# A change to a kernel

A Trainium2 kernel in raw Bass. Each change is traced through the code before it is run; then its result is given, and at the end why.

## The inputs

From the reference program:

~~~python
D_MODEL = 1024
BATCH = 1
SEQ = 512
DEPTH = 1
N_META = 16
HEAD_DIM = 64
SB_HEADS = D_MODEL // (2 * HEAD_DIM)
RW_HEADS = D_MODEL // (2 * HEAD_DIM)
SB_WIDTH = SB_HEADS * HEAD_DIM
RW_WIDTH = RW_HEADS * HEAD_DIM
DECAY_LORA = 64
AAA_LORA = 64
GATE_LORA = 128
RW_SHIFT_WIDTH = 3 * RW_WIDTH + DECAY_LORA + AAA_LORA + GATE_LORA
P_IN = 3 * SB_WIDTH + RW_SHIFT_WIDTH + 2 * D_MODEL
D_FF = -(-8 * D_MODEL // (3 * 256)) * 256
Q_BLOCK = 128
RMS_EPS = 1e-6
GN_EPS = 64e-5
kernel_name = 'hybrid_stickbreak_rwkv7_block'
_drawn_inputs = setup_inputs
def setup_inputs(seed: int = 0) -> dict:
    key = jax.random.key(seed)
    ks = jax.random.split(key, 26)
    nrm = lambda k, shape, s: jax.random.normal(k, shape, jnp.float32) * s
    L = DEPTH
    return {
        'x': nrm(ks[0], (BATCH, SEQ, D_MODEL), 1.0),
        'meta_tokens': nrm(ks[1], (N_META, D_MODEL), 1.0),
        'norm_mix_pre': 1.0 + nrm(ks[2], (L, D_MODEL), 0.05),
        'norm_mix_post': 1.0 + nrm(ks[3], (L, D_MODEL), 0.05),
        'w_in': nrm(ks[4], (L, D_MODEL, P_IN), D_MODEL ** -0.5),
        'rw_shift_mu': jax.random.uniform(ks[5], (L, RW_SHIFT_WIDTH), jnp.float32),
        'rw_decay_up': nrm(ks[6], (L, DECAY_LORA, RW_WIDTH), 0.5 * DECAY_LORA ** -0.5),
        'rw_decay_base': jax.random.uniform(ks[7], (L, RW_WIDTH), jnp.float32, -6.0, -1.0),
        'rw_aaa_up': nrm(ks[8], (L, AAA_LORA, RW_WIDTH), AAA_LORA ** -0.5),
        'rw_aaa_base': nrm(ks[9], (L, RW_WIDTH), 0.1),
        'rw_gate_up': nrm(ks[10], (L, GATE_LORA, RW_WIDTH), GATE_LORA ** -0.5),
        'rw_k_k': 0.85 + nrm(ks[11], (L, RW_WIDTH), 0.1),
        'rw_k_a': 1.0 + nrm(ks[12], (L, RW_WIDTH), 0.1),
        'rw_r_k': nrm(ks[13], (L, RW_HEADS, HEAD_DIM), 0.1),
        'rw_ln_gain': 1.0 + nrm(ks[14], (L, RW_WIDTH), 0.05),
        'rw_ln_bias': nrm(ks[15], (L, RW_WIDTH), 0.02),
        'w_branch_sb': nrm(ks[16], (L, SB_WIDTH, D_MODEL), SB_WIDTH ** -0.5),
        'w_branch_rw': nrm(ks[17], (L, RW_WIDTH, D_MODEL), RW_WIDTH ** -0.5),
        'w_out': nrm(ks[18], (L, D_MODEL, D_MODEL), D_MODEL ** -0.5),
        'norm_ffn_pre': 1.0 + nrm(ks[19], (L, D_MODEL), 0.05),
        'norm_ffn_post': 1.0 + nrm(ks[20], (L, D_MODEL), 0.05),
        'w_ffn_gate': nrm(ks[21], (L, D_MODEL, D_FF), D_MODEL ** -0.5),
        'w_ffn_up': nrm(ks[22], (L, D_MODEL, D_FF), D_MODEL ** -0.5),
        'w_ffn_down': nrm(ks[23], (L, D_FF, D_MODEL), D_FF ** -0.5),
    }
def setup_inputs(seed=0):
    import zlib
    import numpy as np
    out = dict(_drawn_inputs(seed))
    spreads = {}
    factors = {'rw_decay_up': 5.002, 'rw_aaa_base': 2.815, 'rw_ln_bias': 5.548}
    for name, (base, spread) in spreads.items():
        noise = np.random.default_rng([zlib.crc32(name.encode()), seed]).standard_normal(out[name].shape)
        drawn = base * np.exp(spread * noise) if base else spread * noise
        out[name] = __import__('jax').numpy.asarray(drawn.astype(out[name].dtype))
    for name, factor in factors.items():
        out[name] = (out[name] * factor).astype(out[name].dtype)
    return out
~~~

## The kernel

This version passes the check below. Parts that the changes do not touch are left out, as marked.

~~~python
from contextlib import ExitStack
import concourse.bass as bass
from concourse import mybir
F32 = mybir.dt.float32
F32R = mybir.dt.float32r
U8 = mybir.dt.uint8
ALU = mybir.AluOpType
ACT = mybir.ActivationFunctionType
P = 128
D = 1024
SEQ = 512
META = 16
T = META + SEQ
HALF = T // 2
KT = D // P
HD = 64
PAIRS = 4
C = 64
PAD = C - META
NC_ = 1 + SEQ // C
TP = NC_ * C
LEVELS = 6
DFF = 2816
FT = DFF // P
QB = SEQ // P
RMS_EPS = 1e-6
GN_EPS = 64e-5
DEC = 0.6065306597126334
BIG_Z = 40.0
N_ZERO = 13
HIDDEN = -1e30
SQ, SK, SV, RR, RK, RV, XWA, XG, GSB, GRW = 0, 4, 8, 12, 16, 20, 24, 25, 26, 34
V_MU, V_DB, V_AB, V_KK, V_KA, V_RK, V_LG, V_LB = 0, 14, 18, 22, 26, 30, 34, 38
NVEC = 42
K_ID, K_TRI, K_CTRI, K_BLK, K_BDS, K_LE, K_ST, K_RST = 0, 128, 256, 384, 512, 640, 704, 768
NK = K_RST + T
B_X, B_XT, B_BD = 0, LEVELS * C, 2 * LEVELS * C
NB = 4 * LEVELS * C
RAW = 4
SPL = 2
ORDER = [("xwa", XWA, 0), ("xg", XG, 0)]
# ... lines 42 to 44 left out
N_IN = len(ORDER)
AHEAD = 3
MERGE = []
for _j in range(KT + AHEAD):
# ... lines 49 to 52 left out
U_MIX = N_IN
U_OUT = U_MIX + 3 * KT
U_FFN = U_OUT + KT
U_DOWN = U_FFN + 2 * FT
N_UNITS = U_DOWN + FT
N_FFN_LOOP = 2 * FT // RAW
assert U_FFN % SPL == 0 and 2 * FT % RAW == 0 and RAW % SPL == 0
PREP_PE = ["decay", "aaa", "norm", "bonus"]
PREP_ACT = ["sig", "aaa", "ksq", "inc", "inv", "exc", "rnorm"]
PREP_DVE = ["csum", "csum_x", "max", "recip", "kk", "kkn", "a", "bneg", "b", "k_a", "kmod", "rk", "bonus"]
PREP_POOL = ["chunk", "r", "k"]
INV_ITEMS = {"B": ([], [], [], ["b0", "b1"]),
             "A": (["A"], [], ["aab", "xt0", "xtb0", "arb"], ["ix", "ixt", "ixtb"]),
             "AT": (["AT"], [], ["x0"], [])}
for _j in range(1, LEVELS):
    INV_ITEMS[f"W{_j}"] = ([f"W{_j}"], [f"w{_j}", f"wb0_{_j}", f"wb1_{_j}"], [], [])
    INV_ITEMS[f"X{_j}"] = ([f"X{_j}", f"Y{_j}"], [], [f"x{_j}", f"xt{_j}", f"xtb{_j}"], [])
INV_ITEMS[f"X{LEVELS - 1}"] = ([f"Y{LEVELS - 1}"], [], [f"xtb{LEVELS - 1}"], [])
SEQ_ITEMS = {"K": ([], [], [], ["k0", "k1", "a0", "a1", "kh", "bh"]),
             "F": (["F", "T0"], ["bh0", "bh1"], ["aak", "ark"], []),
             "T": (["T1", "T2"], ["kh0", "kh1"], ["vs0", "vs1", "vb0", "vb1"], []),
             "Z": (["Z"], ["z"], [], []),
             "SA": (["SA"], ["sa"], ["decay"], ["sab0", "sab1"]),
             "S": (["S", "OUT"], ["out"], ["s"], ["sb0", "sb1"])}
ATT_ITEMS = {**{f"Q{_j}": ([f"Q{_j}"], [f"z{_j}"], [], [f"m{_j}"] if _j < 4 else []) for _j in range(5)},
# ... lines 78 to 83 left out
ITEMS = {"inv": INV_ITEMS, "seq": SEQ_ITEMS, "att": ATT_ITEMS}
POST_PE = ["mean0", "mean1", "var0", "var1", "gate0", "gate1"]
POST_ACT = ["sq0", "sq1", "sqrt0", "sqrt1", "hi0", "hi1"]
POST_DVE = ["centre0", "centre1", "var0", "recip0", "var1", "recip1"] + \
# ... lines 88 to 91 left out
TAIL_FFN = ["silu", "act", "hi", "lo"]
TAIL_2 = [f"{s}{b}" for b in range(QB) for s in ("ms", "rec")] + \
         [f"{s}{b}" for b in range(QB) for s in ("z", "res")]
FFN_AT = len(TAIL_1)
LAST_AT = FFN_AT + FT * len(TAIL_FFN)
def after(steps, n, step):
    return n * len(steps) + steps.index(step) + 1
def mixing_order():
# ... lines 100 to 105 left out
    inverse = ["A", "AT"] + [f"{s}{j}" for j in range(1, LEVELS) for s in ("W", "X")]
    half = len(inverse) // 2
# ... lines 108 to 110 left out
    for r in range(rounds):
        seq = []
        for c in range(NC_):
            for at, item in ((6, "K"), (8, "F"), (9, "T"), (10, "Z"), (12, "SA"), (13, "S")):
                if r == half * c + at:
# ... lines 116 to 126 left out
MIXING = mixing_order()
MIX_PE, MIX_ACT, MIX_DVE, MIX_POOL = (
    [(kind, n, step) for kind, n, item in MIXING for step in ITEMS[kind][item][e]] for e in range(4))
def upto(steps, kind, n, step):
    return steps.index((kind, n, step)) + 1
def build(nc, x, meta, w_in, w_sb, w_rw, w_out, w_g, w_u, w_d, decay_up, aaa_up, gate_up,
          vecs, g_mix_pre, g_mix_post, g_ffn_pre, g_ffn_post, kf, kb, out):
    with ExitStack() as ctx:
        def sem(name):
            return ctx.enter_context(nc.semaphore(name))
        base = (nc.sbuf_base + 31) // 32 * 32
        end = nc.sbuf_usable_end
        cursor = [base]
        def sb(name, shape, dt=F32):
            size = 1
            for n in shape[1:]:
                size *= n
            size *= 1 if dt == U8 else 4
            t = nc.alloc_sbuf_tensor_at(name, shape, dt, offset=cursor[0])
            cursor[0] += (size + 31) // 32 * 32
            assert cursor[0] <= end, (name, cursor[0], end)
            return t
# ... lines 149 to 155 left out
        consts = sb("consts", [P, NK])
        bytes_ = sb("byte_masks", [P, NB], U8)
# ... lines 158 to 160 left out
        ident = consts[:, K_ID:K_ID + P]
# ... lines 162 to 166 left out
        st_id = consts[:, K_ST:K_ST + C]
# ... lines 168 to 178 left out
        bt = sb("b_t", [P, PAIRS, TP])
        kt = sb("k_t", [P, PAIRS, TP])
        vv = sb("v_t", [P, PAIRS, TP])
        sg = sb("sig_xg", [P, T])
        bonus = sb("bonus", [P, PAIRS, SEQ])
        pc = sb("p_chunk", [P, PAIRS, NC_])
# ... lines 185 to 189 left out
        vrow = sb("vec_rows", [NVEC, P])
        lora = sb("lora", [P, 512])
        cursor[0] = mix_at
# ... lines 193 to 211 left out
        cursor[0] = mix_at
        def bd(name):
            return sb(name, [P, PAIRS, P])
        def st(name):
            return sb(name, [P, PAIRS, C])
        b_bd = bd("b_bd")
        xt_bd = [bd(f"xt_bd{i}") for i in range(3)]
        arb = [st(f"arb{i}") for i in range(3)]
        xt_st = [st(f"xt_st{i}") for i in range(2)]
        w_st = [st(f"w_st{i}") for i in range(2)]
        w_bd = [bd(f"w_bd{i}") for i in range(2)]
        x_st1 = st("x_st1")
        a_bd, k_bd, aak_bd, bh_bd, kh_bd, v_bd, sa_bd, s_bd = (
            bd(n) for n in ("a_bd", "k_bd", "aak_bd", "bh_bd", "kh_bd", "v_bd", "sa_bd", "s_bd"))
        ark = st("ark")
        s_st = st("s_st")
        NS = 1280 + SEQ
        zs0 = sb("scores0", [P, NS])
        sp_ = sb("softplus", [P, NS])
        cursor[0] = raw_at + 2 * 4 * 1024
        aab_bd = [bd(f"aab_bd{i}") for i in range(2)]
        cursor[0] = split_at[1]
        zs = [zs0, sb("scores1", [P, NS])]
        x_st = [st("x_st0"), x_st1]
        cursor[0] = mix_at
# ... lines 237 to 241 left out
        cursor[0] = kv_at
        osb_hi = sb("osb_hi", [P, PAIRS, SEQ], F32R)
        osb_lo = sb("osb_lo", [P, PAIRS, SEQ], F32R)
        cursor[0] = bk_at
        orw_hi = sb("orw_hi", [P, PAIRS, SEQ], F32R)
        orw_lo = sb("orw_lo", [P, PAIRS, SEQ], F32R)
        cursor[0] = mix_at
# ... lines 249 to 253 left out
        cursor[0] = ffn_at
# ... lines 255 to 262 left out
        cursor[0] = act_at
        ztok = [sb(f"z_tok{b}", [P, D]) for b in range(QB)]
        psum = ctx.enter_context(nc.psum_tensor("psum", [P, 8, 512], F32))
        def bank(b, n=512):
            return psum[:, b, 0:n]
        def both(b):
            return psum[:, b:b + 2, 0:HALF]
        def halves(ap):
            return ap.rearrange("p (a b) -> p a b", a=2)
        def quads(b, n):
            return psum[:, b, 0:PAIRS * n].rearrange("p (q n) -> p q n", q=PAIRS)
# ... lines 274 to 280 left out
        w_used = sem("w_used")
# ... lines 282 to 298 left out
        mix_zero = sem("mix_zero")
        mix_pe, mix_act, mix_dve, mix_pool = (sem(f"mix_{e}") for e in ("pe", "act", "dve", "pool"))
# ... lines 301 to 313 left out
        def tile_of(w, f):
            return w[:, f * P:(f + 1) * P].rearrange("(k p) n -> p k n", p=P)
        def raw3(u, k=KT):
            return raw[u % RAW][:, 0:k * P].rearrange("p (k n) -> p k n", k=k)
# ... lines 318 to 337 left out
        def landed(u):
            n = sum(1 + (U_MIX <= v < U_OUT and MERGE[v - U_MIX][0] == "branch")
                    for v in range(u % RAW, u + 1, RAW))
            return 16 * n
        def hi_unit(act, u):
            act.wait_ge(w_in_raw[u % RAW], landed(u))
            if u >= SPL:
                act.wait_ge(w_used, u - SPL + 1)
            nc.scalar.activation(w_hi[u % SPL][:], raw[u % RAW][:], ACT.Copy).then_inc(w_hi_done, 1)
        def lo_unit(dve, u):
            dve.wait_ge(w_hi_done, u + 1)
            nc.vector.tensor_sub(w_lo[u % SPL][:], raw[u % RAW][:],
                                 w_hi[u % SPL][:].bitcast(F32)).then_inc(w_split, 1)
        def products(u, w0, outs, xh, xl, kts, last=False):
            hi, lo = w_hi[u % SPL], w_lo[u % SPL]
            n = 0
            total = 3 * len(kts)
            for i, k in enumerate(kts):
                for w, xs in ((hi, xh), (hi, xl), (lo, xh)):
                    for o, (c0, c1) in outs:
                        mm = nc.tensor.matmul(o, w[:, (w0 + i) * P:(w0 + i + 1) * P], xs[:, k, c0:c1],
                                              start=(n == 0), stop=(n == total - 1))
                    n += 1
            return mm
        WIDTH = [SEQ - P * j for j in range(QB)] + [SEQ]
        OFF = [sum(WIDTH[:j]) for j in range(QB + 1)]
        KEYS = [(META + P * j, P) for j in range(QB)] + [(0, META)]
        PART = (slice(0, NS // 2), slice(NS // 2, NS))
        I0, I1 = (0, 2), (1, 3)
        S0, S1 = 4, 5
        CBANK, QBANK = 6, 7
        def cols(c):
            return slice(c * C, (c + 1) * C)
        def top(ap, h):
            return ap[h * C:(h + 1) * C, :, h * C:(h + 1) * C]
# ... lines 373 to 406 left out
        def _(pool):
# ... lines 408 to 423 left out
            pool.wait_ge(prep_dve, after(PREP_DVE, PAIRS - 1, "bonus"))
            pool.wait_ge(prep_act, after(PREP_ACT, PAIRS - 1, "rnorm"))
            pool.wait_ge(prep_pe, after(PREP_PE, PAIRS - 1, "bonus"))
            pool.wait_ge(v_tp, PAIRS)
            for t in (b_bd, k_bd, a_bd, *w_bd, bh_bd, kh_bd, v_bd, sa_bd, s_st, s_bd):
                g.memset(t[:], 0.0).then_inc(mix_zero, 1)
            g.memset(zs[0][:, OFF[4]:NS], 0.0).then_inc(mix_zero, 1)
            pool.wait_ge(w_used, N_IN)
            g.memset(zs[1][:, OFF[4]:NS], 0.0).then_inc(mix_zero, 1)
            pool.wait_ge(mix_zero, N_ZERO)
            steps = 0
            for kind, n, item in MIXING:
# ... lines 436 to 440 left out
                if (kind, item) == ("inv", "B"):
                    if c:
                        pool.wait_ge(mix_pe, upto(MIX_PE, "inv", c - 1, "A"))
                    for i in range(2):
                        g.tensor_copy(top(b_bd, i), bt[i * C:(i + 1) * C, :, cols(c)]).then_inc(mix_pool, 1)
                if (kind, item) == ("inv", "A"):
                    if c >= 2:
                        pool.wait_ge(mix_pe, upto(MIX_PE, "inv", c - 2, f"Y{LEVELS - 1}"))
                    else:
                        pool.wait_ge(w_used, N_IN)
                    one = st_id.unsqueeze(1).to_broadcast([P, PAIRS, C])
                    g.tensor_copy(x_st[e][:], one).then_inc(mix_pool, 1)
                    g.tensor_copy(xt_st[e][:], one).then_inc(mix_pool, 1)
                    if c >= 3:
                        pool.wait_ge(mix_pe, upto(MIX_PE, "seq", c - 3, "SA"))
                    g.tensor_copy(xt_bd[c % 3][:], ident.unsqueeze(1).to_broadcast([P, PAIRS, P])).then_inc(mix_pool, 1)
                if (kind, item) == ("seq", "K"):
                    pcb = pc[:, :, c:c + 1].to_broadcast([P, PAIRS, C])
                    if c:
                        pool.wait_ge(mix_pe, upto(MIX_PE, "seq", c - 1, "Z"))
                    for src, dst in ((kt, k_bd), (ar[:, 0], a_bd)):
                        for i in range(2):
                            g.tensor_copy(top(dst, i), src[i * C:(i + 1) * C, :, cols(c)]).then_inc(mix_pool, 1)
                    pool.wait_ge(mix_pool, upto(MIX_POOL, "seq", c, "a1"))
                    g.tensor_tensor(kt[:, :, cols(c)], kt[:, :, cols(c)], pcb, ALU.mult).then_inc(mix_pool, 1)
                    g.tensor_tensor(bt[:, :, cols(c)], bt[:, :, cols(c)], pcb, ALU.mult).then_inc(mix_pool, 1)
                if (kind, item) == ("seq", "SA"):
                    pool.wait_ge(mix_act, upto(MIX_ACT, "seq", c, "sa"))
                    for i in range(2):
                        g.tensor_copy(top(sa_bd, i), kt[i * C:(i + 1) * C, :, cols(c)]).then_inc(mix_pool, 1)
                if (kind, item) == ("seq", "S"):
                    pool.wait_ge(mix_dve, upto(MIX_DVE, "seq", c, "s"))
                    pool.wait_ge(mix_pe, upto(MIX_PE, "seq", c, "OUT"))
                    for i in range(2):
                        g.tensor_copy(top(s_bd, i), s_st[i * C:(i + 1) * C]).then_inc(mix_pool, 1)
                if kind == "att" and item[0] == "Q" and item != "Q4":
                    j = int(item[1])
                    pool.wait_ge(mix_act, upto(MIX_ACT, "att", h, f"z{j}"))
                    d = zs[h % 2][:, OFF[j]:OFF[j] + P]
                    g.affine_select(out=d, in_=d, compare_op=ALU.is_gt, fill=HIDDEN, base=0,
                                    pattern=[[1, P]], channel_multiplier=-1).then_inc(mix_pool, 1)
        def late_items():
            gates = [m for m in MERGE if m[0] != "branch"][:2 * AHEAD]
            it = iter(range(2 * AHEAD))
            items = [("osb", 0)]
            for r in range(2):
                items += [("mean", r), ("unit", next(it)), ("var", r), ("unit", next(it)), ("gate", r),
                          ("unit", next(it))]
            return items + [("unit", i) for i in range(2 * AHEAD, len(MERGE))]
        LATE = late_items()
        def gate_no(i):
            kind, j = MERGE[i]
            return 2 * j + (kind == "gate_rw")
        def y_of(p):
            return ar[:, 0, p, C:TP]
        def norm_cols(b):
            return (0, META) if b == 4 else (META + P * b, P)
        @block.scalar
        def _(act):
            s_ = nc.scalar
            def norm_hi(n, width, c0):
                for h in range(2):
                    act.wait_ge(n_tp, n + h + 1)
                    s_.activation(h_hi[:, 4 * h:4 * h + 4, c0:c0 + width], quads((n + h) % 4, width),
                                  ACT.Copy).then_inc(n_hi, 1)
# ... lines 506 to 578 left out
            for kind, n, s in MIXING:
                c = h = n
                e = c % 2
                if kind == "inv" and s[0] == "W":
                    act.wait_ge(mix_pe, upto(MIX_PE, "inv", c, s))
                    s_.activation(w_st[e][:], quads(I0[e], C), ACT.Copy).then_inc(mix_act, 1)
                    for i in range(2):
                        s_.activation(top(w_bd[e], i), quads(I0[e], C)[i * C:(i + 1) * C],
                                      ACT.Copy).then_inc(mix_act, 1)
                if kind == "seq":
                    for name, it, bnk, dst in (("T0", "F", S1, bh_bd), ("T1", "T", S0, kh_bd)):
                        if s == it:
                            act.wait_ge(mix_pe, upto(MIX_PE, "seq", c, name))
                            for i in range(2):
                                s_.activation(top(dst, i), quads(bnk, P)[0:C, :, i * C:(i + 1) * C],
                                              ACT.Copy).then_inc(mix_act, 1)
                    if s == "Z":
                        act.wait_ge(mix_pe, upto(MIX_PE, "seq", c, "Z"))
                        s_.activation(bt[:, :, cols(c)], quads(S0, C), ACT.Copy).then_inc(mix_act, 1)
                    if s == "SA":
                        act.wait_ge(mix_pe, upto(MIX_PE, "seq", c, "SA"))
                        s_.activation(kt[:, :, cols(c)], quads(S1, C), ACT.Copy).then_inc(mix_act, 1)
                    if s == "S":
                        act.wait_ge(mix_pe, upto(MIX_PE, "seq", c, "OUT"))
                        s_.activation(ar[:, 0, :, cols(c)], quads(S0, C), ACT.Copy).then_inc(mix_act, 1)
                if kind == "att":
                    hp, hr = h // 2, h % 2
# ... lines 606 to 669 left out
            def tail_squares(n):
                for b in range(QB):
                    s_.activation(ztok[b][:], psum[:, 2 * b:2 * b + 2, :], ACT.Square,
                                  accum_out=small[:, b:b + 1]).then_inc(tail_sq, 1)
# ... lines 674 to 706 left out
        def _(dve):
            v_ = nc.vector
            def norm_lo(n, width, c0):
                for h in range(2):
                    dve.wait_ge(n_hi, n + h + 1)
                    v_.tensor_sub(h_lo[:, 4 * h:4 * h + 4, c0:c0 + width], quads((n + h) % 4, width),
                                  h_hi[:, 4 * h:4 * h + 4, c0:c0 + width].bitcast(F32)).then_inc(n_lo, 1)
# ... lines 714 to 795 left out
            def pairs_of(ap):
                return ap.unsqueeze(1).to_broadcast([P, PAIRS, ap.shape[1]])
            def twice(ap):
                return ap.unsqueeze(2).to_broadcast([P, PAIRS, 2, C])
            def bd4(ap):
                return ap.rearrange("p q (h n) -> p q h n", h=2)
            def mask4(ap):
                return ap.rearrange("p (h n) -> p h n", h=2).unsqueeze(1).to_broadcast([P, PAIRS, 2, C])
            for kind, n, s in MIXING:
                c = h = n
                e = c % 2
                x_t = xt_bd[c % 3]
                if kind == "inv" and s == "A":
                    dve.wait_ge(mix_pe, upto(MIX_PE, "inv", c, "A"))
                    ab, rb = quads(I0[e], P)[:, :, 0:C], quads(I0[e], P)[:, :, C:P]
                    v_.tensor_tensor(bd4(aab_bd[e]), twice(ab), mask4(bd_strict), ALU.mult).then_inc(mix_dve, 1)
                    dve.wait_ge(mix_pool, upto(MIX_POOL, "inv", c, "ixtb"))
                    v_.copy_predicated(xt_st[e][:], pairs_of(bytes_[:, B_XT:B_XT + C]), ab).then_inc(mix_dve, 1)
                    v_.copy_predicated(bd4(x_t), mask4(bytes_[:, B_BD:B_BD + P]), twice(ab)).then_inc(mix_dve, 1)
                    v_.tensor_tensor(arb[c % 3][:], rb, pairs_of(st_le), ALU.mult).then_inc(mix_dve, 1)
                if kind == "inv" and s == "AT":
                    dve.wait_ge(mix_pe, upto(MIX_PE, "inv", c, "AT"))
                    v_.copy_predicated(x_st[e][:], pairs_of(bytes_[:, B_X:B_X + C]), quads(I1[e], C)).then_inc(mix_dve, 1)
                if kind == "inv" and s[0] == "X":
                    j = int(s[1])
                    dve.wait_ge(mix_pe, upto(MIX_PE, "inv", c, f"Y{j}"))
                    y = psum[:, I1[e], PAIRS * C:2 * PAIRS * C].rearrange("p (q n) -> p q n", q=PAIRS)
                    if j < LEVELS - 1:
                        m = B_X + j * C
                        v_.copy_predicated(x_st[e][:], pairs_of(bytes_[:, m:m + C]), quads(I1[e], C)).then_inc(mix_dve, 1)
                        m = B_XT + j * C
                        v_.copy_predicated(xt_st[e][:], pairs_of(bytes_[:, m:m + C]), y).then_inc(mix_dve, 1)
                    m = B_BD + j * P
                    v_.copy_predicated(bd4(x_t), mask4(bytes_[:, m:m + P]), twice(y)).then_inc(mix_dve, 1)
                if kind == "seq" and s == "F":
                    dve.wait_ge(mix_pe, upto(MIX_PE, "seq", c, "F"))
                    ak, rk = quads(S0, P)[:, :, 0:C], quads(S0, P)[:, :, C:P]
                    v_.tensor_tensor(bd4(aak_bd), twice(ak), mask4(bd_strict), ALU.mult).then_inc(mix_dve, 1)
                    v_.tensor_tensor(ark[:], rk, pairs_of(st_le), ALU.mult).then_inc(mix_dve, 1)
                if kind == "seq" and s == "T":
                    dve.wait_ge(mix_pe, upto(MIX_PE, "seq", c, "T2"))
                    for i in range(2):
                        v_.tensor_copy(vv[i * C:(i + 1) * C, :, cols(c)],
                                       quads(S1, P)[0:C, :, i * C:(i + 1) * C]).then_inc(mix_dve, 1)
                    for i in range(2):
                        v_.tensor_copy(top(v_bd, i), quads(S1, P)[0:C, :, i * C:(i + 1) * C]).then_inc(mix_dve, 1)
                if kind == "seq" and s == "SA":
                    dve.wait_ge(mix_pe, upto(MIX_PE, "seq", c, "SA"))
                    pcb = pc[:, :, c:c + 1].to_broadcast([P, PAIRS, C])
                    v_.tensor_tensor(bt[:, :, cols(c)], s_st[:], pcb, ALU.mult).then_inc(mix_dve, 1)
                if kind == "seq" and s == "S":
                    dve.wait_ge(mix_pe, upto(MIX_PE, "seq", c, "S"))
                    dve.wait_ge(mix_dve, upto(MIX_DVE, "seq", c, "decay"))
                    if c:
                        dve.wait_ge(mix_pool, upto(MIX_POOL, "seq", c - 1, "sb1"))
                    v_.tensor_tensor(s_st[:], quads(S1, C), bt[:, :, cols(c)], ALU.add).then_inc(mix_dve, 1)
                if kind == "att" and s == "M":
                    dve.wait_ge(mix_act, upto(MIX_ACT, "att", h, "z4"))
                    dve.wait_ge(mix_pool, upto(MIX_POOL, "att", h, "m3"))
                    if h:
# ... lines 856 to 922 left out
            def mean_square(at, steps, b, name, squares):
                dve.wait_ge(tail_sq, squares)
                v_.tensor_scalar(small[:, 8 + b:9 + b], small[:, b:b + 1], 1.0 / D, RMS_EPS,
                                 ALU.mult, ALU.add).then_inc(tail_dve, 1)
                dve.wait_ge(tail_dve, at + steps.index(f"ms{name}{b}") + 1)
                v_.reciprocal(small[:, 16 + b:17 + b], small[:, 8 + b:9 + b]).then_inc(tail_dve, 1)
            def add_normed(at, steps, b, row, roots):
                dve.wait_ge(tail_rs, roots)
                v_.scalar_tensor_tensor(ztok[b][:].rearrange("p (a n) -> p a n", a=2), psum[:, 2 * b:2 * b + 2, :],
                                        small[:, 24 + b:25 + b], grows[:, row, :].rearrange("p (a n) -> p a n", a=2),
                                        ALU.mult, ALU.mult).then_inc(tail_dve, 1)
                dve.wait_ge(tail_dve, at + steps.index(f"z{b}") + 1)
                v_.tensor_add(resid[:, b, :], resid[:, b, :], ztok[b][:]).then_inc(tail_dve, 1)
# ... lines 936 to 978 left out
        def _(pe):
            t_ = nc.tensor
            def norm_transpose(n, src, width):
                for h in range(2):
                    if n + h >= 4:
                        pe.wait_ge(n_lo, n + h - 3)
                    for k in range(4):
                        f = (4 * h + k) * P
                        mm = t_.transpose(quads((n + h) % 4, width)[:, k, :], src[0:width, f:f + P],
                                          ident[0:width, 0:width])
                    mm.then_inc(n_tp, 1)
# ... lines 990 to 1046 left out
            def pairs(outs, terms):
                for p in range(PAIRS):
                    for i, (w, m) in enumerate(terms):
                        mm = t_.matmul(outs[:, p, :], w(p), m(p), start=(i == 0), stop=(i == len(terms) - 1))
                return mm
            def whole(t):
                return lambda p: t[:, p, :]
            LAST = LEVELS - 1
            for kind, n, s in MIXING:
# ... lines 1056 to 1059 left out
                if kind == "inv" and s == "A":
                    pe.wait_ge(mix_pool, upto(MIX_POOL, "inv", c, "b1"))
                    if c >= 2:
                        pe.wait_ge(mix_act, upto(MIX_ACT, "inv", c - 2, f"wb1_{LAST}"))
                    pairs(quads(I0[e], P), [(whole(b_bd), a_and_r)]).then_inc(mix_pe, 1)
                if kind == "inv" and s == "AT":
                    pe.wait_ge(mix_dve, upto(MIX_DVE, "inv", c, "aab"))
                    pairs(quads(I1[e], C), [(whole(aab_bd[e]), lambda p: st_id)]).then_inc(mix_pe, 1)
                if kind == "inv" and s[0] == "W":
                    j = int(s[1])
                    pe.wait_ge(mix_dve, upto(MIX_DVE, "inv", c, f"x{j - 1}"))
                    pairs(quads(I0[e], C), [(whole(aab_bd[e]), whole(x_st[e]))]).then_inc(mix_pe, 1)
                if kind == "inv" and s[0] == "X":
                    j = int(s[1])
                    pe.wait_ge(mix_dve, upto(MIX_DVE, "inv", c, "x0" if j == 1 else f"xtb{j - 1}"))
                    if j < LAST:
                        pe.wait_ge(mix_act, upto(MIX_ACT, "inv", c, f"w{j}"))
                        pairs(quads(I1[e], C), [(whole(xt_bd[c % 3]), whole(w_st[e]))]).then_inc(mix_pe, 1)
                    pe.wait_ge(mix_act, upto(MIX_ACT, "inv", c, f"wb1_{j}"))
                    y = psum[:, I1[e], PAIRS * C:2 * PAIRS * C].rearrange("p (q n) -> p q n", q=PAIRS)
                    pairs(y, [(whole(w_bd[e]), whole(xt_st[e]))]).then_inc(mix_pe, 1)
# ... lines 1081 to 1099 left out
                if kind == "seq" and s == "Z":
                    pe.wait_ge(mix_act, upto(MIX_ACT, "seq", c, "kh1"))
                    pe.wait_ge(mix_dve, upto(MIX_DVE, "seq", c, "vb1"))
                    pairs(quads(S0, C), [(whole(a_bd), whole(s_st)), (whole(aak_bd), at_c(vv))]).then_inc(mix_pe, 1)
                if kind == "seq" and s == "SA":
                    pe.wait_ge(mix_act, upto(MIX_ACT, "seq", c, "z"))
                    pe.wait_ge(mix_dve, upto(MIX_DVE, "inv", c, f"xtb{LAST}"))
                    pairs(quads(S1, C), [(whole(xt_bd[c % 3]), at_c(bt))]).then_inc(mix_pe, 1)
                if kind == "seq" and s == "S":
                    pe.wait_ge(mix_act, upto(MIX_ACT, "seq", c, "sa"))
                    pairs(quads(S1, C), [(whole(bh_bd), at_c(kt)), (whole(kh_bd), at_c(vv))]).then_inc(mix_pe, 1)
                    pe.wait_ge(mix_pool, upto(MIX_POOL, "seq", c, "sab1"))
                    r_c = lambda p: ar[:, 1, p, cols(c)]
                    pairs(quads(S0, C), [(whole(s_bd), r_c), (whole(v_bd), whole(ark)),
                                         (whole(sa_bd), whole(arb[c % 3]))]).then_inc(mix_pe, 1)
                if kind == "att":
                    hp, hr = h // 2, h % 2
# ... lines 1117 to 1188 left out
            def token_major(u0, n, hi, lo):
                for k in range(n):
                    u = u0 + k
                    pe.wait_ge(w_split, u + 1)
                    passes = ((hi, w_hi[u % SPL]), (hi, w_lo[u % SPL]), (lo, w_hi[u % SPL]))
                    for b in range(QB):
                        for i, (xs, w) in enumerate(passes):
                            for h in range(2):
                                mm = t_.matmul(bank(2 * b + h), xs[:, k, P * b:P * b + P], w[:, 512 * h:512 * h + 512],
                                               start=(k == 0 and i == 0), stop=(k == n - 1 and i == 2))
                    mm.then_inc(w_used, 1)
# ... lines 1200 to 1217 left out
def tables():
    import numpy as np
    i = np.arange(P)
    row, col = i[:, None], i[None, :]
# ... lines 1222 to 1225 left out
    head = row // C == col // C
# ... lines 1227 to 1230 left out
    f[:, K_ST:K_ST + C] = s == t
    f[:, K_RST:K_RST + T] = (np.arange(T)[None, :] + PAD) % C != 0
    b = np.zeros((P, NB), np.float32)
    for j in range(LEVELS):
        def joins(t, s):
            return (t >> (j + 1) == s >> (j + 1)) & (t >> j & 1 == 1) & (s >> j & 1 == 0)
        b[:, B_X + j * C:B_X + (j + 1) * C] = joins(i[:, None] % C, np.arange(C)[None, :])
        b[:, B_XT + j * C:B_XT + (j + 1) * C] = joins(np.arange(C)[None, :], i[:, None] % C)
        b[:, B_BD + j * P:B_BD + (j + 1) * P] = head & joins(col % C, row % C)
    return f, b
def kernel(**inputs):
    import numpy as np
    import concourse.bacc as bacc
    from concourse.bass_utils import run_bass_kernel_spmd
    a = {k: np.ascontiguousarray(v) for k, v in inputs.items()}
    vecs = np.concatenate([a[k].reshape(-1, P) for k in (
        "rw_shift_mu", "rw_decay_base", "rw_aaa_base", "rw_k_k", "rw_k_a", "rw_r_k", "rw_ln_gain", "rw_ln_bias")])
    kf, kb = tables()
    arrays = {
        "x": a["x"][0], "meta": a["meta_tokens"], "w_in": a["w_in"][0], "w_sb": a["w_branch_sb"][0],
        "w_rw": a["w_branch_rw"][0], "w_out": a["w_out"][0], "w_g": a["w_ffn_gate"][0],
        "w_u": a["w_ffn_up"][0], "w_d": a["w_ffn_down"][0], "decay_up": a["rw_decay_up"][0],
        "aaa_up": a["rw_aaa_up"][0], "gate_up": a["rw_gate_up"][0], "vecs": vecs,
        "g_mix_pre": a["norm_mix_pre"], "g_mix_post": a["norm_mix_post"],
        "g_ffn_pre": a["norm_ffn_pre"], "g_ffn_post": a["norm_ffn_post"], "kf": kf, "kb": kb,
    }
    nc = bacc.Bacc("TRN2", target_bir_lowering=False, num_devices=1)
    args = [nc.dram_tensor(f"in_{n}", v.shape, mybir.dt.from_np(v.dtype), kind="ExternalInput").ap()
            for n, v in arrays.items()]
    out = nc.dram_tensor("out", (SEQ, D), F32, kind="ExternalOutput").ap()
    build(nc, *args, out)
    r = run_bass_kernel_spmd(nc, [{f"in_{n}": np.ascontiguousarray(v) for n, v in arrays.items()}], core_ids=[0])
    return r.results[0]["out"].reshape(1, SEQ, D)
~~~

## The check

Each version is built for the chip and then run in the instruction-level simulator with its race detector on. The run must end, and the outputs must be finite and agree with the reference within bounds. A version can fail by a data race, a semaphore race, a deadlock, NaN or inf, wrong values, a read of memory that it has not written, or a refusal by the build. The simulator fills memory that was never written with NaN and refuses most reads of bytes that still belong to an earlier tile.

## Change 1, to the kernel above

~~~diff
--- before.py
+++ after.py
@@ -27,15 +27,14 @@
 GN_EPS = 64e-5
 DEC = 0.6065306597126334
 BIG_Z = 40.0
-N_ZERO = 13
+N_ZERO = 9
 HIDDEN = -1e30
 SQ, SK, SV, RR, RK, RV, XWA, XG, GSB, GRW = 0, 4, 8, 12, 16, 20, 24, 25, 26, 34
 V_MU, V_DB, V_AB, V_KK, V_KA, V_RK, V_LG, V_LB = 0, 14, 18, 22, 26, 30, 34, 38
 NVEC = 42
-K_ID, K_TRI, K_CTRI, K_BLK, K_BDS, K_LE, K_ST, K_RST = 0, 128, 256, 384, 512, 640, 704, 768
+K_ID, K_TRI, K_CTRI, K_BLK, K_BDS, K_LE, K_RST = 0, 128, 256, 384, 512, 640, 704
 NK = K_RST + T
-B_X, B_XT, B_BD = 0, LEVELS * C, 2 * LEVELS * C
-NB = 4 * LEVELS * C
+NB = LEVELS * P
 RAW = 4
 SPL = 2
 ORDER = [("xwa", XWA, 0), ("xg", XG, 0)]
@@ -62,18 +61,16 @@
 PREP_DVE = ["csum", "csum_x", "max", "recip", "kk", "kkn", "a", "bneg", "b", "k_a", "kmod", "rk", "bonus"]
 PREP_POOL = ["chunk", "r", "k"]
 INV_ITEMS = {"B": ([], [], [], ["b0", "b1"]),
-             "A": (["A"], [], ["aab", "xt0", "xtb0", "arb"], ["ix", "ixt", "ixtb"]),
-             "AT": (["AT"], [], ["x0"], [])}
-for _j in range(1, LEVELS):
-    INV_ITEMS[f"W{_j}"] = ([f"W{_j}"], [f"w{_j}", f"wb0_{_j}", f"wb1_{_j}"], [], [])
-    INV_ITEMS[f"X{_j}"] = ([f"X{_j}", f"Y{_j}"], [], [f"x{_j}", f"xt{_j}", f"xtb{_j}"], [])
-INV_ITEMS[f"X{LEVELS - 1}"] = ([f"Y{LEVELS - 1}"], [], [f"xtb{LEVELS - 1}"], [])
+             "A": (["A"], [], ["aab", "xt0", "arb"], ["ixt"]),
+             **{f"W{_j}": ([f"W{_j}"], [f"w{_j}"], [], []) for _j in range(1, LEVELS)},
+             **{f"Y{_j}": ([f"Y{_j}"], [], [f"xt{_j}"], []) for _j in range(1, LEVELS)},
+             **{f"R{_j}": ([f"R{_j}"], [], [f"x{_j}"], []) for _j in range(LEVELS - 1)}}
 SEQ_ITEMS = {"K": ([], [], [], ["k0", "k1", "a0", "a1", "kh", "bh"]),
              "F": (["F", "T0"], ["bh0", "bh1"], ["aak", "ark"], []),
-             "T": (["T1", "T2"], ["kh0", "kh1"], ["vs0", "vs1", "vb0", "vb1"], []),
+             "T": (["T1", "T2"], ["kh0", "kh1"], ["v0", "v1"], []),
              "Z": (["Z"], ["z"], [], []),
-             "SA": (["SA"], ["sa"], ["decay"], ["sab0", "sab1"]),
-             "S": (["S", "OUT"], ["out"], ["s"], ["sb0", "sb1"])}
+             "SA": (["SA"], ["sa"], ["decay"], []),
+             "S": (["OUT", "S"], ["out"], ["s"], [])}
 ATT_ITEMS = {**{f"Q{_j}": ([f"Q{_j}"], [f"z{_j}"], [], [f"m{_j}"] if _j < 4 else []) for _j in range(5)},
              "M": ([], [], ["min1", "min0"], []),
              "E1": ([], ["exp1"], [], []), "E0": ([], ["exp0"], [], []),
@@ -103,7 +100,7 @@
         nxt = [("att", h + 1, f"Q{j}") if h + 1 < heads else None for j in range(5)]
         own = [("att", h, s) for s in ("M", "E1", "E0", "L1", "L0", "C3", "C2", "C1", "C0", "C4", "V1", "V0", "O")]
         att += own[:5] + [i for j in range(5) for i in (nxt[j], own[5 + j]) if i] + own[10:]
-    inverse = ["A", "AT"] + [f"{s}{j}" for j in range(1, LEVELS) for s in ("W", "X")]
+    inverse = ["A", "R0"] + [f"{s}{j}" for j in range(1, LEVELS) for s in ("W", "Y", "R")][:-1]
     half = len(inverse) // 2
     rounds = half * (NC_ - 1) + len(inverse) + 2
     order = [("inv", 0, "B")]
@@ -111,8 +108,8 @@
     for r in range(rounds):
         seq = []
         for c in range(NC_):
-            for at, item in ((6, "K"), (8, "F"), (9, "T"), (10, "Z"), (12, "SA"), (13, "S")):
-                if r == half * c + at:
+            for at, item in ((-7, "K"), (-5, "F"), (-4, "T"), (-2, "Z"), (0, "SA"), (1, "S")):
+                if r == half * c + len(inverse) + at:
                     seq.append(("seq", c, item))
             if c and r == half * c - 2:
                 seq.append(("inv", c, "B"))
@@ -164,7 +161,6 @@
         blk = consts[:, K_BLK:K_BLK + P]
         bd_strict = consts[:, K_BDS:K_BDS + P]
         st_le = consts[:, K_LE:K_LE + C]
-        st_id = consts[:, K_ST:K_ST + C]
         reset = consts[:, K_RST:K_RST + T]
         h_hi = sb("h_hi", [P, KT, T], F32R)
         h_lo = sb("h_lo", [P, KT, T], F32R)
@@ -187,8 +183,7 @@
         xn = [sb(f"x_norm{i}", [P, D]) for i in range(5)]
         g_row = sb("g_row", [P, D])
         masks_f = sb("masks_f", [P, NB])
-        vrow = sb("vec_rows", [NVEC, P])
-        lora = sb("lora", [P, 512])
+        norm_end = cursor[0]
         cursor[0] = mix_at
         stage = [sb(f"shift_in{i}", [P, T + 1]) for i in range(3)]
         diff = sb("shift_diff", [P, T])
@@ -209,6 +204,9 @@
         bneg = sb("b_neg", [P, T])
         kmod = sb("k_mod", [P, T])
         rkp = sb("rk_prod", [P, T])
+        cursor[0] = max(cursor[0], norm_end)
+        vrow = sb("vec_rows", [NVEC, P])
+        lora = sb("lora", [P, 512])
         cursor[0] = mix_at
         def bd(name):
             return sb(name, [P, PAIRS, P])
@@ -217,14 +215,11 @@
         b_bd = bd("b_bd")
         xt_bd = [bd(f"xt_bd{i}") for i in range(3)]
         arb = [st(f"arb{i}") for i in range(3)]
-        xt_st = [st(f"xt_st{i}") for i in range(2)]
-        w_st = [st(f"w_st{i}") for i in range(2)]
+        x_bd = [bd(f"x_bd{i}") for i in range(2)]
         w_bd = [bd(f"w_bd{i}") for i in range(2)]
-        x_st1 = st("x_st1")
-        a_bd, k_bd, aak_bd, bh_bd, kh_bd, v_bd, sa_bd, s_bd = (
-            bd(n) for n in ("a_bd", "k_bd", "aak_bd", "bh_bd", "kh_bd", "v_bd", "sa_bd", "s_bd"))
+        a_bd, k_bd, aak_bd, bh_bd, kh_bd, v_bd, z_bd, sa_bd, s_bd = (
+            bd(n) for n in ("a_bd", "k_bd", "aak_bd", "bh_bd", "kh_bd", "v_bd", "z_bd", "sa_bd", "s_bd"))
         ark = st("ark")
-        s_st = st("s_st")
         NS = 1280 + SEQ
         zs0 = sb("scores0", [P, NS])
         sp_ = sb("softplus", [P, NS])
@@ -232,7 +227,6 @@
         aab_bd = [bd(f"aab_bd{i}") for i in range(2)]
         cursor[0] = split_at[1]
         zs = [zs0, sb("scores1", [P, NS])]
-        x_st = [st("x_st0"), x_st1]
         cursor[0] = mix_at
         mg_hi = sb("merged_hi", [P, KT, SEQ], F32R)
         mg_lo = sb("merged_lo", [P, KT, SEQ], F32R)
@@ -425,7 +419,7 @@
             pool.wait_ge(prep_act, after(PREP_ACT, PAIRS - 1, "rnorm"))
             pool.wait_ge(prep_pe, after(PREP_PE, PAIRS - 1, "bonus"))
             pool.wait_ge(v_tp, PAIRS)
-            for t in (b_bd, k_bd, a_bd, *w_bd, bh_bd, kh_bd, v_bd, sa_bd, s_st, s_bd):
+            for t in (b_bd, k_bd, a_bd, bh_bd, kh_bd, v_bd, s_bd):
                 g.memset(t[:], 0.0).then_inc(mix_zero, 1)
             g.memset(zs[0][:, OFF[4]:NS], 0.0).then_inc(mix_zero, 1)
             pool.wait_ge(w_used, N_IN)
@@ -444,13 +438,6 @@
                     for i in range(2):
                         g.tensor_copy(top(b_bd, i), bt[i * C:(i + 1) * C, :, cols(c)]).then_inc(mix_pool, 1)
                 if (kind, item) == ("inv", "A"):
-                    if c >= 2:
-                        pool.wait_ge(mix_pe, upto(MIX_PE, "inv", c - 2, f"Y{LEVELS - 1}"))
-                    else:
-                        pool.wait_ge(w_used, N_IN)
-                    one = st_id.unsqueeze(1).to_broadcast([P, PAIRS, C])
-                    g.tensor_copy(x_st[e][:], one).then_inc(mix_pool, 1)
-                    g.tensor_copy(xt_st[e][:], one).then_inc(mix_pool, 1)
                     if c >= 3:
                         pool.wait_ge(mix_pe, upto(MIX_PE, "seq", c - 3, "SA"))
                     g.tensor_copy(xt_bd[c % 3][:], ident.unsqueeze(1).to_broadcast([P, PAIRS, P])).then_inc(mix_pool, 1)
@@ -464,15 +451,6 @@
                     pool.wait_ge(mix_pool, upto(MIX_POOL, "seq", c, "a1"))
                     g.tensor_tensor(kt[:, :, cols(c)], kt[:, :, cols(c)], pcb, ALU.mult).then_inc(mix_pool, 1)
                     g.tensor_tensor(bt[:, :, cols(c)], bt[:, :, cols(c)], pcb, ALU.mult).then_inc(mix_pool, 1)
-                if (kind, item) == ("seq", "SA"):
-                    pool.wait_ge(mix_act, upto(MIX_ACT, "seq", c, "sa"))
-                    for i in range(2):
-                        g.tensor_copy(top(sa_bd, i), kt[i * C:(i + 1) * C, :, cols(c)]).then_inc(mix_pool, 1)
-                if (kind, item) == ("seq", "S"):
-                    pool.wait_ge(mix_dve, upto(MIX_DVE, "seq", c, "s"))
-                    pool.wait_ge(mix_pe, upto(MIX_PE, "seq", c, "OUT"))
-                    for i in range(2):
-                        g.tensor_copy(top(s_bd, i), s_st[i * C:(i + 1) * C]).then_inc(mix_pool, 1)
                 if kind == "att" and item[0] == "Q" and item != "Q4":
                     j = int(item[1])
                     pool.wait_ge(mix_act, upto(MIX_ACT, "att", h, f"z{j}"))
@@ -581,10 +559,7 @@
                 e = c % 2
                 if kind == "inv" and s[0] == "W":
                     act.wait_ge(mix_pe, upto(MIX_PE, "inv", c, s))
-                    s_.activation(w_st[e][:], quads(I0[e], C), ACT.Copy).then_inc(mix_act, 1)
-                    for i in range(2):
-                        s_.activation(top(w_bd[e], i), quads(I0[e], C)[i * C:(i + 1) * C],
-                                      ACT.Copy).then_inc(mix_act, 1)
+                    s_.activation(w_bd[e][:], quads(I0[e], P), ACT.Copy).then_inc(mix_act, 1)
                 if kind == "seq":
                     for name, it, bnk, dst in (("T0", "F", S1, bh_bd), ("T1", "T", S0, kh_bd)):
                         if s == it:
@@ -592,12 +567,10 @@
                             for i in range(2):
                                 s_.activation(top(dst, i), quads(bnk, P)[0:C, :, i * C:(i + 1) * C],
                                               ACT.Copy).then_inc(mix_act, 1)
-                    if s == "Z":
-                        act.wait_ge(mix_pe, upto(MIX_PE, "seq", c, "Z"))
-                        s_.activation(bt[:, :, cols(c)], quads(S0, C), ACT.Copy).then_inc(mix_act, 1)
-                    if s == "SA":
-                        act.wait_ge(mix_pe, upto(MIX_PE, "seq", c, "SA"))
-                        s_.activation(kt[:, :, cols(c)], quads(S1, C), ACT.Copy).then_inc(mix_act, 1)
+                    for name, bnk, dst in (("Z", S0, z_bd), ("SA", S1, sa_bd)):
+                        if s == name:
+                            act.wait_ge(mix_pe, upto(MIX_PE, "seq", c, name))
+                            s_.activation(dst[:], quads(bnk, P), ACT.Copy).then_inc(mix_act, 1)
                     if s == "S":
                         act.wait_ge(mix_pe, upto(MIX_PE, "seq", c, "OUT"))
                         s_.activation(ar[:, 0, :, cols(c)], quads(S0, C), ACT.Copy).then_inc(mix_act, 1)
@@ -804,29 +777,20 @@
             for kind, n, s in MIXING:
                 c = h = n
                 e = c % 2
-                x_t = xt_bd[c % 3]
                 if kind == "inv" and s == "A":
                     dve.wait_ge(mix_pe, upto(MIX_PE, "inv", c, "A"))
                     ab, rb = quads(I0[e], P)[:, :, 0:C], quads(I0[e], P)[:, :, C:P]
                     v_.tensor_tensor(bd4(aab_bd[e]), twice(ab), mask4(bd_strict), ALU.mult).then_inc(mix_dve, 1)
-                    dve.wait_ge(mix_pool, upto(MIX_POOL, "inv", c, "ixtb"))
-                    v_.copy_predicated(xt_st[e][:], pairs_of(bytes_[:, B_XT:B_XT + C]), ab).then_inc(mix_dve, 1)
-                    v_.copy_predicated(bd4(x_t), mask4(bytes_[:, B_BD:B_BD + P]), twice(ab)).then_inc(mix_dve, 1)
+                    dve.wait_ge(mix_pool, upto(MIX_POOL, "inv", c, "ixt"))
+                    v_.copy_predicated(bd4(xt_bd[c % 3]), mask4(bytes_[:, 0:P]), twice(ab)).then_inc(mix_dve, 1)
                     v_.tensor_tensor(arb[c % 3][:], rb, pairs_of(st_le), ALU.mult).then_inc(mix_dve, 1)
-                if kind == "inv" and s == "AT":
-                    dve.wait_ge(mix_pe, upto(MIX_PE, "inv", c, "AT"))
-                    v_.copy_predicated(x_st[e][:], pairs_of(bytes_[:, B_X:B_X + C]), quads(I1[e], C)).then_inc(mix_dve, 1)
-                if kind == "inv" and s[0] == "X":
-                    j = int(s[1])
-                    dve.wait_ge(mix_pe, upto(MIX_PE, "inv", c, f"Y{j}"))
-                    y = psum[:, I1[e], PAIRS * C:2 * PAIRS * C].rearrange("p (q n) -> p q n", q=PAIRS)
-                    if j < LEVELS - 1:
-                        m = B_X + j * C
-                        v_.copy_predicated(x_st[e][:], pairs_of(bytes_[:, m:m + C]), quads(I1[e], C)).then_inc(mix_dve, 1)
-                        m = B_XT + j * C
-                        v_.copy_predicated(xt_st[e][:], pairs_of(bytes_[:, m:m + C]), y).then_inc(mix_dve, 1)
-                    m = B_BD + j * P
-                    v_.copy_predicated(bd4(x_t), mask4(bytes_[:, m:m + P]), twice(y)).then_inc(mix_dve, 1)
+                if kind == "inv" and s[0] == "Y":
+                    dve.wait_ge(mix_pe, upto(MIX_PE, "inv", c, s))
+                    m = int(s[1]) * P
+                    v_.copy_predicated(xt_bd[c % 3][:], pairs_of(bytes_[:, m:m + P]), quads(I1[e], P)).then_inc(mix_dve, 1)
+                if kind == "inv" and s[0] == "R":
+                    dve.wait_ge(mix_pe, upto(MIX_PE, "inv", c, s))
+                    v_.tensor_copy(x_bd[e][:], quads(I1[e], P)).then_inc(mix_dve, 1)
                 if kind == "seq" and s == "F":
                     dve.wait_ge(mix_pe, upto(MIX_PE, "seq", c, "F"))
                     ak, rk = quads(S0, P)[:, :, 0:C], quads(S0, P)[:, :, C:P]
@@ -835,20 +799,15 @@
                 if kind == "seq" and s == "T":
                     dve.wait_ge(mix_pe, upto(MIX_PE, "seq", c, "T2"))
                     for i in range(2):
-                        v_.tensor_copy(vv[i * C:(i + 1) * C, :, cols(c)],
-                                       quads(S1, P)[0:C, :, i * C:(i + 1) * C]).then_inc(mix_dve, 1)
-                    for i in range(2):
                         v_.tensor_copy(top(v_bd, i), quads(S1, P)[0:C, :, i * C:(i + 1) * C]).then_inc(mix_dve, 1)
                 if kind == "seq" and s == "SA":
                     dve.wait_ge(mix_pe, upto(MIX_PE, "seq", c, "SA"))
-                    pcb = pc[:, :, c:c + 1].to_broadcast([P, PAIRS, C])
-                    v_.tensor_tensor(bt[:, :, cols(c)], s_st[:], pcb, ALU.mult).then_inc(mix_dve, 1)
+                    pcb = pc[:, :, c:c + 1].to_broadcast([P, PAIRS, P])
+                    v_.tensor_tensor(z_bd[:], s_bd[:], pcb, ALU.mult).then_inc(mix_dve, 1)
                 if kind == "seq" and s == "S":
                     dve.wait_ge(mix_pe, upto(MIX_PE, "seq", c, "S"))
                     dve.wait_ge(mix_dve, upto(MIX_DVE, "seq", c, "decay"))
-                    if c:
-                        dve.wait_ge(mix_pool, upto(MIX_POOL, "seq", c - 1, "sb1"))
-                    v_.tensor_tensor(s_st[:], quads(S1, C), bt[:, :, cols(c)], ALU.add).then_inc(mix_dve, 1)
+                    v_.tensor_tensor(s_bd[:], quads(S1, P), z_bd[:], ALU.add).then_inc(mix_dve, 1)
                 if kind == "att" and s == "M":
                     dve.wait_ge(mix_act, upto(MIX_ACT, "att", h, "z4"))
                     dve.wait_ge(mix_pool, upto(MIX_POOL, "att", h, "m3"))
@@ -1060,24 +1019,20 @@
                 if kind == "inv" and s == "A":
                     pe.wait_ge(mix_pool, upto(MIX_POOL, "inv", c, "b1"))
                     if c >= 2:
-                        pe.wait_ge(mix_act, upto(MIX_ACT, "inv", c - 2, f"wb1_{LAST}"))
+                        pe.wait_ge(mix_act, upto(MIX_ACT, "inv", c - 2, f"w{LAST}"))
                     pairs(quads(I0[e], P), [(whole(b_bd), a_and_r)]).then_inc(mix_pe, 1)
-                if kind == "inv" and s == "AT":
-                    pe.wait_ge(mix_dve, upto(MIX_DVE, "inv", c, "aab"))
-                    pairs(quads(I1[e], C), [(whole(aab_bd[e]), lambda p: st_id)]).then_inc(mix_pe, 1)
+                if kind == "inv" and s[0] == "R":
+                    pe.wait_ge(mix_dve, upto(MIX_DVE, "inv", c, f"xt{s[1]}"))
+                    for p in range(PAIRS):
+                        mm = t_.transpose(quads(I1[e], P)[:, p, :], xt_bd[c % 3][:, p, :], ident)
+                    mm.then_inc(mix_pe, 1)
                 if kind == "inv" and s[0] == "W":
                     j = int(s[1])
                     pe.wait_ge(mix_dve, upto(MIX_DVE, "inv", c, f"x{j - 1}"))
-                    pairs(quads(I0[e], C), [(whole(aab_bd[e]), whole(x_st[e]))]).then_inc(mix_pe, 1)
-                if kind == "inv" and s[0] == "X":
-                    j = int(s[1])
-                    pe.wait_ge(mix_dve, upto(MIX_DVE, "inv", c, "x0" if j == 1 else f"xtb{j - 1}"))
-                    if j < LAST:
-                        pe.wait_ge(mix_act, upto(MIX_ACT, "inv", c, f"w{j}"))
-                        pairs(quads(I1[e], C), [(whole(xt_bd[c % 3]), whole(w_st[e]))]).then_inc(mix_pe, 1)
-                    pe.wait_ge(mix_act, upto(MIX_ACT, "inv", c, f"wb1_{j}"))
-                    y = psum[:, I1[e], PAIRS * C:2 * PAIRS * C].rearrange("p (q n) -> p q n", q=PAIRS)
-                    pairs(y, [(whole(w_bd[e]), whole(xt_st[e]))]).then_inc(mix_pe, 1)
+                    pairs(quads(I0[e], P), [(whole(aab_bd[e]), whole(x_bd[e]))]).then_inc(mix_pe, 1)
+                if kind == "inv" and s[0] == "Y":
+                    pe.wait_ge(mix_act, upto(MIX_ACT, "inv", c, f"w{s[1]}"))
+                    pairs(quads(I1[e], P), [(whole(w_bd[e]), whole(xt_bd[c % 3]))]).then_inc(mix_pe, 1)
                 if kind == "seq" and s in ("F", "T"):
                     if s == "F":
                         pe.wait_ge(mix_pool, upto(MIX_POOL, "seq", c, "k1"))
@@ -1099,19 +1054,18 @@
                         mm.then_inc(mix_pe, 1)
                 if kind == "seq" and s == "Z":
                     pe.wait_ge(mix_act, upto(MIX_ACT, "seq", c, "kh1"))
-                    pe.wait_ge(mix_dve, upto(MIX_DVE, "seq", c, "vb1"))
-                    pairs(quads(S0, C), [(whole(a_bd), whole(s_st)), (whole(aak_bd), at_c(vv))]).then_inc(mix_pe, 1)
+                    pe.wait_ge(mix_dve, upto(MIX_DVE, "seq", c, "v1"))
+                    pairs(quads(S0, P), [(whole(a_bd), whole(s_bd)), (whole(aak_bd), whole(v_bd))]).then_inc(mix_pe, 1)
                 if kind == "seq" and s == "SA":
                     pe.wait_ge(mix_act, upto(MIX_ACT, "seq", c, "z"))
-                    pe.wait_ge(mix_dve, upto(MIX_DVE, "inv", c, f"xtb{LAST}"))
-                    pairs(quads(S1, C), [(whole(xt_bd[c % 3]), at_c(bt))]).then_inc(mix_pe, 1)
+                    pe.wait_ge(mix_dve, upto(MIX_DVE, "inv", c, f"xt{LAST}"))
+                    pairs(quads(S1, P), [(whole(xt_bd[c % 3]), whole(z_bd))]).then_inc(mix_pe, 1)
                 if kind == "seq" and s == "S":
                     pe.wait_ge(mix_act, upto(MIX_ACT, "seq", c, "sa"))
-                    pairs(quads(S1, C), [(whole(bh_bd), at_c(kt)), (whole(kh_bd), at_c(vv))]).then_inc(mix_pe, 1)
-                    pe.wait_ge(mix_pool, upto(MIX_POOL, "seq", c, "sab1"))
                     r_c = lambda p: ar[:, 1, p, cols(c)]
                     pairs(quads(S0, C), [(whole(s_bd), r_c), (whole(v_bd), whole(ark)),
                                          (whole(sa_bd), whole(arb[c % 3]))]).then_inc(mix_pe, 1)
+                    pairs(quads(S1, P), [(whole(bh_bd), whole(sa_bd)), (whole(kh_bd), whole(v_bd))]).then_inc(mix_pe, 1)
                 if kind == "att":
                     hp, hr = h // 2, h % 2
                     rows = slice(hr * HD, (hr + 1) * HD)
@@ -1228,15 +1182,12 @@
     f[:, K_BDS:K_BDS + P] = head & (row < col)
     s, t = i[:, None] % C, np.arange(C)[None, :]
     f[:, K_LE:K_LE + C] = s <= t
-    f[:, K_ST:K_ST + C] = s == t
     f[:, K_RST:K_RST + T] = (np.arange(T)[None, :] + PAD) % C != 0
     b = np.zeros((P, NB), np.float32)
     for j in range(LEVELS):
         def joins(t, s):
             return (t >> (j + 1) == s >> (j + 1)) & (t >> j & 1 == 1) & (s >> j & 1 == 0)
-        b[:, B_X + j * C:B_X + (j + 1) * C] = joins(i[:, None] % C, np.arange(C)[None, :])
-        b[:, B_XT + j * C:B_XT + (j + 1) * C] = joins(np.arange(C)[None, :], i[:, None] % C)
-        b[:, B_BD + j * P:B_BD + (j + 1) * P] = head & joins(col % C, row % C)
+        b[:, j * P:(j + 1) * P] = head & joins(col % C, row % C)
     return f, b
 def kernel(**inputs):
     import numpy as np
~~~

### Trace

1. Hunks in order.
 - `N_ZERO` 13→9; `K_ST` goes, `K_RST` 704; `NB` 1536→768.
 - `INV_ITEMS` becomes A, W, Y, R; `SEQ_ITEMS` loses `vs*`, `sab*`, `sb*`, and "S" lists OUT before S.
 - `mixing_order`: a new `inverse` and new seq offsets.
 - SBUF: `vrow` and `lora` move past prep; `x_bd`, `z_bd` are added; `xt_st`, `w_st`, `x_st`, `s_st` go.
 - Pool: fewer memsets; ix/ixt, sa and s copies removed.
 - ACT: `w_bd`, `z_bd`, `sa_bd` are copied whole from banks I0, S0, S1.
 - DVE: masked update of `xt_bd`, copy to `x_bd`, decay into `z_bd`, sum into `s_bd`.
 - PE: transposes R in I1; W, Y, Z, SA, S at 128 columns.
 - `tables`: one mask family.

2. Zero count. The list `b_bd, k_bd, a_bd, bh_bd, kh_bd, v_bd, s_bd` is 7, plus two score memsets: 9. `pool.wait_ge(mix_zero, N_ZERO)` is met exactly.

3. Item lists against issue. A: PE 1, DVE aab, xt0, arb (3 increments in that order), Pool ixt (1). W: one ACT. Y: one DVE. R: one DVE. T: DVE v0, v1. Z and SA: one ACT each; SA also one DVE. S: PE issues OUT then S, as listed. Pool K gives six increments as before. Every printed `upto` name exists: `w5`, `xt5`, `v1`, `xt{j}`, `x{j-1}` for j-1 in 0..4.

4. Schedule. `inverse` has 2+15-1 = 16 entries, `half` 8, `rounds` 64+16+2 = 82. For chunk c: Y5 in round 8c+15, K 8c+9, F +11, T +12, Z +14, SA +16, S +17. The last S is round 81, inside 82. Does a wait point forwards? Pool K(c) waits for Z(c-1), round 8c+6. Pool A(c) waits for SA(c-3), round 8c-8. PE A(c) waits for w5(c-2), round 8c-3. SA waits for xt5, one round earlier. B(c), round 8c-2, waits for A(c-1). All point backwards. Parts of `mixing_order` are left out, but these placements are printed.

5. Inverse algebra. `aab_bd` is [s,t], strict and within the head, so W = `aab_bd`.T @ `x_bd` = A X. Y = W.T @ X^T = (X A X)^T, and mask j takes block 21 at level j, with `head & joins(col % C, row % C)` matching transposed storage. `xt_bd` starts from the identity, and level 0 is A itself under mask 0 at bytes 0:128; level 5 uses 640:768 = NB. The off-head parts are exactly zero in all operands, which replaces the zeroed `w_bd`.

6. PSUM in the inverse, c=0, banks 0 and 1. A fills bank 0; DVE reads it three times. R0 writes bank 1 after xt0. Could W1 overwrite bank 0 while arb reads it? W1 waits for `x0`, whose count lies after arb. DVE x0 reads bank 1; Y1 writes bank 1 after w1, which follows W1, which waited for x0. R1 waits for xt1, the reader of Y1. W2 waits for x1, which is behind R1, xt1, Y1, w1: bank 0 is free. At c=2, A waits for w5(0); R0(2) waits for xt0(2), a later DVE count than xt5(0). Every bank handover has a wait chain.

7. SBUF in the inverse. ACT w_j overwrites `w_bd`, last read by Y_{j-1}, earlier on PE than the W_j that ACT waits for; the Trainium skill's TensorE page states matmuls complete in program order. DVE x_j overwrites `x_bd` after R_j, behind W_j. DVE xt_j changes `xt_bd` after Y_j read it, and xt_{j-1} is complete through R and W. `aab_bd[e]` for c+2 is rewritten after A(c+2), behind W5(c). `arb[c%3]` is rewritten behind OUT(c-3), round 8c-7. The removed `w_used` wait guarded `x_st`, now gone, and the Pool already waits `w_used, N_IN` before the loop.

8. Operand legality. R transposes fp32 [128,128] into fp32 PSUM, four outputs of 128 columns filling one bank. `copy_predicated` has out, mask and data of [128,4,128]; DVE takes just one tensor from PSUM. `s_bd` add reads one PSUM and one SBUF tensor. Pool touches no PSUM. Each pair closes its group before the next start in the bank.

9. State recurrence, c=0. Z = `a_bd`.T S + `aak_bd`.T V, both block diagonal. ACT writes all of `z_bd`, SA reads it, ACT writes all of `sa_bd`. Does decay overwrite `z_bd` too early? DVE first waits for SA on PE. OUT reads the old `s_bd` before S on PE; DVE waits for S and then for `decay` before writing `s_bd`. S gives [k,v] from `bh_bd`, `kh_bd`, and decay multiplies rows k by `pc`: right orientation. No operand is unwritten: `v_bd` and `s_bd` are zeroed first, and PE reaches them through Pool counts later than `mix_zero`.

10. Next trip, c=1. Could ACT z(1) overwrite `z_bd` while DVE s(0) reads it? Z(1) waits for v1(1), round 20, a DVE count after s(0), round 17. The same wait orders `s_bd` for Z(1), and decay(1) follows through SA(1). At c=8 the same chain ends with s in round 81. The removed `sb1` wait guarded `s_st`, gone.

11. Banks S0, S1. Z fills S0, z reads it, OUT waits for `sa`, behind z. SA writes S1 after v1 read T2. S waits for `sa`. F(c+1) must not overtake ACT out(c) or DVE s(c); the waits after `k1` in F and T are left out. Their text is unchanged, and the old K(c+1) in round 6c+12 preceded S(c) in 6c+13, so `k1` never gave that protection; those lines carried it themselves.

12. Dead copies. `vv`, `kt`, `bt` no longer receive v, sa, z or decay; their printed readers now take `v_bd`, `sa_bd`, `z_bd`. `kt` and `bt` still get the Pool scaling for the transposes.

13. Space. Mixing region before: 14 bd at 2048, 10 st at 1024, 14336 of scores and softplus = 53248. After: 17 bd, 4 st, 14336 = 34816+4096+14336 = 53248. Unchanged. `vrow` and `lora` (512+2048) sit after max(prep end, norm end). Without the move, the smaller `masks_f` would pull `lora` down 3072 bytes toward prep buffers; now it overlaps neither phase. Later aliases start after the Pool's `prep_pe` wait. The prep total is partly left out, so that sum cannot be formed.

14. Later aliases. `merged_hi` and `merged_lo` end 32768 bytes in, now over half of `z_bd` (31744 to 33792). Its last reader is DVE s(8), which precedes every DVE post step; the merge needs those post results. Ordered, as far as printed lines show.

15. Weighing: no fault found. The riskiest new access is `z_bd` serving both as Z result and decay; it closes with `pe.wait_ge(mix_dve, upto(MIX_DVE, "seq", c, "v1"))` and the SA wait on DVE. What remains is the unseen F/T waits and the prep space. The forecast is a pass.

Verdict before the run: it passes the check (chance of passing: 86 in 100).

### Result

The version passed the check.

## Why change 1 passed

A near version failed with a data race:

~~~text
RaceCondition: Serialization hazard (Pool instruction with Q7 core 4 writing SBUF partitions 64-79 then Pool instruction with Q7 core 0 writing SBUF partitions 64-79): the earlier instruction is Pool instruction #35 and engine Pool is only synchronized with Pool instructions through #34 when the current instruction issues; two Q7 cores both reading, or both writing, the same 16 SBUF partitions at the same time can corrupt data and hang the Pool engine (seen on trn2 hardware). Make the Pool engine wait for the earlier instruction's completion before it issues the current one.
Earlier instruction:
[cut]
~~~

From that version to this one:

~~~diff
--- before.py
+++ after.py
@@ -28,5 +28,5 @@
 DEC = 0.6065306597126334
 BIG_Z = 40.0
-N_ZERO = 8
+N_ZERO = 9
 HIDDEN = -1e30
 SQ, SK, SV, RR, RK, RV, XWA, XG, GSB, GRW = 0, 4, 8, 12, 16, 20, 24, 25, 26, 34
~~~

The change drops memsets (`*w_bd`, `sa_bd`, and `s_st` with its buffer), so the wait has to be recounted. Seven tensors remain in the first loop and the two `zs` regions add two, making nine increments of `mix_zero`. `N_ZERO = 9` makes `pool.wait_ge(mix_zero, N_ZERO)` hold the Pool queue until every memset is complete.

The near version has `N_ZERO = 8`. Its message says that Pool is synchronized only through #34 while #35 is still open. Likely #35 is the last memset, `g.memset(zs[1][:, OFF[4]:NS], 0.0)`, in which core 4 writes partitions 64-79. The later instruction is likely the `b1` copy to `top(b_bd, 1)`: it starts at partition 64, so its core 0 writes 64-79. The bytes differ, but two cores write the same 16 partitions at once.

The rule comes from the message. The Trainium skill's GPSIMD page adds that consecutive Pool instructions are no barrier between the cores. In the kernel before the change, thirteen memsets matched `N_ZERO = 13`.

For the rest, the PE waits of Z and SA stay, some under new names. S loses the `sab1` wait on PE and the `sb1` wait on DVE, because the Pool copies they named are gone. DVE waits for `SA` on PE before decay overwrites `z_bd`, and `OUT` now precedes `S`, so it reads the old `s_bd`.

On a chip. No chip run of this version is shown, and a pass in the simulator leaves that open.

The trace in hindsight. The forecast was right. Step 2 decided it: "7, plus two score memsets: 9" recounts correctly. It checked the count only and did not name what a short count exposes, two Q7 cores on the same 16 partitions.

Step 4 is false in one number: "PE A(c) waits for w5(c-2), round 8c-3". W5 has index 14, so the round is 8(c-2)+14 = 8c-2; the wait still points backwards. The step also says that "these placements are printed", which holds for the seq items and for B only: the lines that place the other inverse items are left out, and their rounds are inferred from the index in `inverse`.

The other counts hold, among them 16 items, 82 rounds, 53248 bytes on both sides, and `z_bd` at 31744 to 33792. Steps 4, 11, 13 and 14 rested partly on left-out lines. The pass settles, for the simulator, the doubts about the unseen F and T waits and about the prep space.

To carry over. When a change removes memsets behind one counted wait on the Pool queue, recount the increments against the constant, since a wait one short leaves the last memset open. Then check whether a following Pool instruction starts at another partition, which puts a different Q7 core on the same 16 partitions.
